# A change to a kernel

A Trainium2 kernel in raw Bass. Each change is traced through the code before it is run; then its result is given, and at the end why.

## The inputs

From the reference program:

~~~python
D_MODEL = 1024
BATCH = 1
SEQ = 256
DEPTH = 2
N_A = DEPTH // 2
N_B = DEPTH - N_A
CONV_W = 3
D_FF = 2816
N_HEADS = 16
N_KV_GROUPS = 4
HPG = N_HEADS // N_KV_GROUPS
HEAD_DIM = 64
CMP_LEN = 32
CMP_STRIDE = 16
CMP_HIDDEN = 128
SLC_LEN = 64
N_SEL = 16
WINDOW = 512
Q_BLOCK = 128
BAND = WINDOW + Q_BLOCK
N_BUCKETS = 32
MAX_DISTANCE = 128
N_KV_SLOTS = 6
EPS = 1e-6
NEG = -1e30
kernel_name = 'yoco_shortconv_nsa_hybrid'
_drawn_inputs = setup_inputs
def setup_inputs(seed: int = 0) -> dict:
    key = jax.random.key(seed)
    k = jax.random.split(key, 20)
    def nrm(kk, shape, scale):
        return jax.random.normal(kk, shape, jnp.float32) * scale
    def gain(kk, shape):
        return 1.0 + 0.02 * jax.random.normal(kk, shape, jnp.float32)
    d, f, hd = D_MODEL, D_FF, N_HEADS * HEAD_DIM
    return {
        'x': nrm(k[0], (BATCH, SEQ, d), 1.0),
        'mix_norm': gain(k[1], (DEPTH, d)),
        'a_w_in': nrm(k[2], (N_A, d, 3 * d), d ** -0.5),
        'a_conv': nrm(k[3], (N_A, CONV_W, d), CONV_W ** -0.5),
        'a_w_out': nrm(k[4], (N_A, d, d), d ** -0.5),
        'ffn_norm': gain(k[5], (DEPTH, d)),
        'ffn_up': nrm(k[6], (DEPTH, d, 2 * f), d ** -0.5),
        'ffn_conv': nrm(k[7], (DEPTH, CONV_W, 2 * f), CONV_W ** -0.5),
        'ffn_down': nrm(k[8], (DEPTH, f, d), f ** -0.5),
        'kv_norm': gain(k[9], (d,)),
        'w_kv': nrm(k[10], (d, N_KV_SLOTS * N_KV_GROUPS * HEAD_DIM), d ** -0.5),
        'cmp_pe': nrm(k[11], (2, CMP_LEN, HEAD_DIM), 0.1),
        'cmp_w1': nrm(k[12], (2, CMP_LEN * HEAD_DIM, CMP_HIDDEN), (CMP_LEN * HEAD_DIM) ** -0.5),
        'cmp_b1': nrm(k[13], (2, CMP_HIDDEN), 0.02),
        'cmp_w2': nrm(k[14], (2, CMP_HIDDEN, HEAD_DIM), CMP_HIDDEN ** -0.5),
        'b_w_qg': nrm(k[15], (N_B, d, hd + 3 * N_HEADS), d ** -0.5),
        'b_w_o': nrm(k[16], (N_B, hd, d), hd ** -0.5),
        'rel_bias': nrm(k[17], (N_BUCKETS, N_HEADS), 0.5),
        'final_norm': gain(k[18], (d,)),
    }
def setup_inputs(seed=0):
    import zlib
    import numpy as np
    out = dict(_drawn_inputs(seed))
    spreads = {}
    factors = {'ffn_norm': 3.358, 'kv_norm': 8.0, 'cmp_pe': 11.04, 'cmp_b1': 47.85, 'final_norm': 8.418}
    for name, (base, spread) in spreads.items():
        noise = np.random.default_rng([zlib.crc32(name.encode()), seed]).standard_normal(out[name].shape)
        drawn = base * np.exp(spread * noise) if base else spread * noise
        out[name] = jnp.asarray(drawn.astype(out[name].dtype))
    for name, factor in factors.items():
        out[name] = (out[name] * factor).astype(out[name].dtype)
    return out
~~~

## The kernel

This version passes the check below. Parts that the changes do not touch are left out, as marked.

~~~python
import math
from contextlib import ExitStack
import numpy as np
import concourse.bass as bass
from concourse import mybir
ALU = mybir.AluOpType
ACT = mybir.ActivationFunctionType
F32 = mybir.dt.float32
F32R = mybir.dt.float32r
P = 128
D = 1024
T = 256
KT = D // P
F = 2816
FU = F // P
AU = D // P
HEADS = 16
# ... lines 18 to 20 left out
CL, CS = 32, 16
NC = (T - CL) // CS + 1
BUCKETS = 32
# ... lines 24 to 26 left out
PW = 1024
# ... lines 28 to 34 left out
GAIN = {"mix0": 0, "ffn0": 1, "kv": 2, "mix1": 3, "ffn1": 4, "final": 5}
B_ORDER = ([("val", t) for t in range(4)] + [("cmp", t) for t in range(4)] + [("key", t) for t in range(4)]
           + [("w1", 0), ("gate", 0), ("w1", 1), ("q", 0), ("w1", 2), ("q", 1), ("w1", 3)] + [("q", t) for t in range(2, 8)]
           + [("o", t) for t in range(8)])
NB = len(B_ORDER)
# ... lines 40 to 46 stand in the diff
def q_index(t):
    return B_ORDER.index(("q", t))
NC0 = (P - CL) // CS + 1
def plan_pieces():
    order = [("a", "up", u, c) for u in range(AU) for c in range(3)]
    order += [("f0", "up", u, c) for u in range(FU) for c in range(2)]
    order += [("b", "up", b, 0) for b in range(NB)]
    order += [("f1", "up", u, c) for u in range(FU) for c in range(2)]
# ... lines 55 to 57 left out
    for keys in (order, downs):
        used, turns = {}, {}
        for n, key in enumerate(keys):
            st, kind, u, c = key
            if kind == "up":
                slot = {"a": 3 * (u % 2) + c, "b": (u + 2) % 6}.get(st, 2 * (u % 3) + c)
            else:
                slot = UP_SLOTS + (u % 3 if st != "a" else {AU - 2: 2, AU - 1: 0}.get(u, u % 2))
# ... lines 66 to 69 left out
def bucket_of(dist):
    half = BUCKETS // 2
# ... lines 72 to 81 left out
def build(nc, xT, xt, par, final, hot, rel, a_up, a_down, f_up, f_down, b_up, b_down, scratch, out):
    piece = plan_pieces()
    ctx = ExitStack()
    with ctx:
        def sb(name, shape, dt=F32):
            return ctx.enter_context(nc.sbuf_tensor(name, shape, dt))
# ... lines 88 to 95 stand in the diff
        w_lo = sb("w_lo", [P, UP_SLOTS + DOWN_SLOTS, PW], F32R)
        staged = sb("staged", [P, UP_SLOTS + 1, PW])
        bias = sb("bias", [P, HEADS, T])
        x_first = bias[:, 0:KT, :]
        y = sb("y", [P, 2, 16 * 4 * NC], F32R)
        y_hi, y_lo = y[:, 0, :], y[:, 1, :]
        params = sb("params", [P, NPAR])
        rstd = sb("rstd", [P, T])
        sums = sb("sums", [P, 6])
        ones = sb("ones", [P, P])
        ident = sb("ident", [P, P])
        eps = sb("eps", [P, 1])
        vc = sb("vc", [2 * 32, 2, 2 * HD])
        WORK = 8736
        work = sb("work", [P, WORK])
        def part(at, n, rows=P):
            return work[0:rows, at:at + n]
        shifted = part(0, 3 * 2 * 258).rearrange("p (r c t) -> p r c t", r=3, c=2)
# ... lines 114 to 119 stand in the diff
        rows_sb = part(5440, 384, HEADS)
        rstd2 = part(5840, T)
        tokens = part(0, 2048).rearrange("p (j g t) -> p j g t", j=2, g=GROUPS)
        block_in = part(2048, 16 * 4 * NC)
        gelu = part(3008, 5 * 120).rearrange("p (k n) -> p k n", k=5)
        gateT = part(3616, T, 3 * HEADS)
        HW = 3 * T
        ends_soft = part(0, 2 * 4 * 32).rearrange("p (r k h n) -> p r k h n", r=2, k=2, h=2)
# ... lines 128 to 146 left out
        rstd_t = sb("rstd_t", [P, 4])
        tiny = sb("tiny", [P, 12])
        psum = ctx.enter_context(nc.psum_tensor("bank", [P, 8, 512], F32))
        bank = [psum[:, i, :] for i in range(8)]
        landed = [sem(f"landed{s}") for s in range(UP_SLOTS + 1)]
        x_landed = [sem(f"x_landed{b}") for b in range(4)]
        par_landed, hot_landed, bias_landed = sem("par_landed"), sem("hot_landed"), sem("bias_landed")
        hi_up, lo_up, used_up = sem("hi_up"), sem("lo_up"), sem("used_up")
        hi_down, lo_down, used_down = sem("hi_down"), sem("lo_down"), sem("used_down")
        scaled, tapped, convolved, silued, y_done, y_hi_done, y_lo_done = (
            {s: sem(f"{n}_{s}") for s in ("a", "f0", "f1")}
            for n in ("scaled", "tapped", "convolved", "silued", "y_done", "y_hi_done", "y_lo_done"))
        acc_done, x_new = sem("acc_done"), sem("x_new")
        gx_hi_done, gx_lo_done = sem("gx_hi_done"), sem("gx_lo_done")
# ... lines 161 to 167 stand in the diff
        rows_stored = sem("rows_stored")
        b_evacuated, tokens_shifted, block_done = sem("b_evacuated"), sem("tokens_shifted"), sem("block_done")
        block_hi_done, block_lo_done = sem("block_hi_done"), sem("block_lo_done")
        vals_done, gate_read, gate_exp, gate_turned, gate_step, gate_done = (
            sem("vals_done"), sem("gate_read"), sem("gate_exp"), sem("gate_turned"), sem("gate_step"), sem("gate_done"))
        pre_gelu, gelu_step, gelu_tanh, hidden_done = sem("pre_gelu"), sem("gelu_step"), sem("gelu_tanh"), sem("hidden_done")
        cmp_mm, cmp_done = sem("cmp_mm"), sem("cmp_done")
        scored, biased, exped = sem("scored"), sem("biased"), sem("exped")
        recipd, weighted, normed, normed_far = sem("recipd"), sem("weighted"), sem("normed"), sem("normed_far")
        turned0, turned1, probs0, probs1 = sem("turned0"), sem("turned1"), sem("probs0"), sem("probs1")
        headed, o_hi_done, o_lo_done = sem("headed"), sem("o_hi_done"), sem("o_lo_done")
        zeroed = sem("zeroed")
        out_done, stored = sem("out_done"), sem("stored")
        NORM = {"a": 0, "f0": 1, "b": 2, "f1": 3, "end": 4}
        GAIN_OF = {"a": "mix0", "f0": "ffn0", "b": "kv", "f1": "ffn1"}
# ... lines 183 to 187 left out
        PER = {"a": 2, "f0": 6, "f1": 6}
        def gain(name, kt):
            at = PAR["gains"] + GAIN[name] * KT + kt
            return params[:, at:at + 1]
        def tap(st, c, i, k, which):
            if st == "a":
                at = PAR["a_taps"] + 3 * k + which + 3 * PER[st] * i
            else:
                at = PAR["f_taps"] + 3 * ((int(st[1]) * 2 + c) * FU + k) + which + 3 * PER[st] * i
            return params[:, bass.ds(at, 1)]
        def piece_of(st, kind, k, c):
            return piece[(st, kind, k, c)]
        def before(q, st, kind):
            if st[0] == "f" and kind == "down":
                return max(-1 if q["prev"] is None else q["prev"], q["n"] - DOWN_SLOTS)
# ... lines 203 to 209 stand in the diff
        ACC = {"a": 4, "f0": 0, "b": 0, "f1": 4}
# ... lines 211 to 216 stand in the diff
        def turned_x(st, kt):
            return bank[TURNED[st] + kt % 4][:, kt // 4 * T:(kt // 4 + 1) * T]
        def q_bank(t):
            return bank[{0: 2, 1: 4, 2: 5}.get(t, 7)][:, 0:T]
        block = ctx.enter_context(nc.Block())
        @block.sync
        def _(sp):
            def load(st, kind, k, c, i=0):
# ... lines 225 to 228 left out
                if kind == "up":
                    if q["prev"] is not None:
                        sp.wait_ge(lo_up, q["prev"] + 1 + move)
# ... lines 232 to 269 left out
            ups("f0", 0)
            load("a", "down", AU - 2, 0)
            ups("f0", 1)
# ... lines 273 to 290 left out
                    ups("f1", 0)
                    ups("f1", 1)
# ... lines 293 to 318 left out
                nc.gpsimd.tensor_tensor(w_lo[:, q["slot"], :], staged[:, min(q["slot"], UP_SLOTS), :],
                                        w_hi[:, q["slot"], :].bitcast(F32), ALU.subtract).then_inc(lo, 1)
# ... lines 321 to 356 left out
        def _(act):
# ... lines 358 to 364 left out
            def lead(st, kind, k, c, i=0):
                q = piece_of(st, kind, k, c)
                move = stride(st, kind) * i
                s = min(q["slot"], UP_SLOTS)
                hi, used = (hi_up, used_up) if kind == "up" else (hi_down, used_down)
                if kind == "up":
                    act.wait_ge(landed[s], 16 * q["turn"] + (32 if st[0] == "f" else 16) * i)
                else:
                    act.wait_ge(landed[s], 16 * (q["n"] + 1) + 16 * move)
                last = before(q, st, kind)
                if last is not None and last >= 0:
                    act.wait_ge(used, last + 1 + move)
                n = 8 * 3 * HEADS if st == "b" and B_ORDER[k][0] == "gate" else PW
                nc.scalar.activation(w_hi[:, q["slot"], 0:n], staged[:, s, 0:n], ACT.Copy).then_inc(hi, 1)
            def square(t, cols, at):
                nc.scalar.activation(squares[:, cols], x[:, t, cols], ACT.Square,
                                     accum_out=sums[:, at:at + 1]).then_inc(squared, 1)
            def norm_a():
                act.wait_ge(par_landed, 16)
                for b in range(4):
                    act.wait_ge(x_landed[b], 16)
                    for kt in (2 * b, 2 * b + 1):
                        nc.scalar.activation(gx_hi[:, kt, :], x_first[:, kt, :], ACT.Copy,
                                             scale=gain(GAIN_OF["a"], kt)).then_inc(gx_hi_done, 1)
# ... lines 389 to 394 left out
                for t in range(2):
                    if t:
                        act.wait_ge(squared, 1)
                    square(t, slice(0, D), t)
                act.wait_ge(squared, 2)
                nc.scalar.activation(rstd_t[:, 2:4], sums[:, 0:2], ACT.Sqrt, bias=eps[:], scale=1.0 / D).then_inc(deviated, 1)
                for c in range(3):
                    lead("a", "up", 1, c)
# ... lines 403 to 429 stand in the diff
                ring = 2 if st == "a" else 3
                r = k % ring
                u = k + PER[st] * i
                early, middle, late = ahead
                for q in early:
                    lead(*q)
                if st != "a":
                    act.wait_ge(used_up, piece_of(st, "up", k, 1)["n"] + 1 + stride(st, "up") * i)
                    nc.scalar.activation(shifted[:, r, :, 2:2 + T], pair_of(st, k, 1), ACT.Copy).then_inc(lo_read[st], 1)
                for c in range(1 if st == "a" else 2):
                    if c == 0:
                        act.wait_ge(scaled[st], u + 1)
                    nc.scalar.activation(conv[:, r, c, :], shifted[:, r, c, 2:2 + T], ACT.Copy,
                                         scale=tap(st, c, i, k, 2)).then_inc(tapped[st], 1)
# ... lines 444 to 453 left out
                nc.scalar.activation(y_hi[:, r * T:(r + 1) * T], conv[:, r, 1, :], ACT.Copy).then_inc(y_hi_done[st], 1)
# ... lines 455 to 480 left out
            for b, (what, t) in enumerate(B_ORDER):
                if b in (6, 8):
                    j = b // 2 - 3
                    act.wait_ge(b_evacuated, 2 * j + 2)
                    nc.scalar.activation(tokens[HD:P, j, :, 0:T - 1], tokens[0:HD, j, :, 1:T], ACT.Copy).then_inc(tokens_shifted, 1)
                if b in (10, 12):
                    j = 0 if b == 10 else 1
                    act.wait_ge(block_done, j + 1)
                    if j:
                        act.wait_ge(used_up, UB + B_ORDER.index(("key", 3)) + 1)
                    nc.scalar.activation(blocks[j][:, 0, :], block_in, ACT.Copy).then_inc(block_hi_done, 1)
                if what == "val" and t == 3:
                    act.wait_ge(used_up, UB + b + 1)
                    for k in range(2):
                        nc.scalar.activation(vals[:, k, :], bank[k][:], ACT.Copy).then_inc(vals_done, 1)
# ... lines 496 to 498 left out
                if (what, t) == ("q", 2):
                    act.wait_ge(gelu_step, 3)
                    nc.scalar.activation(gelu[:, 3, :], gelu[:, 2, :], ACT.Tanh, scale=math.sqrt(2 / math.pi)).then_inc(gelu_tanh, 1)
# ... lines 502 to 512 left out
            def keep_turned(h):
# ... lines 514 to 516 left out
                nc.scalar.activation(probsT[:, h % 2, 0:512], bank[4][:], ACT.Copy).then_inc(probs0, 1)
            def lead_heads(i):
                act.wait_ge(headed, i + 1)
                nc.scalar.activation(gx_hi[:, i, :].rearrange("p (k t) -> p k t", k=2), backwards(bank[6][:, 0:T]),
                                     ACT.Copy).then_inc(o_hi_done, 1)
            exps(0)
            exps(1)
            for i in range(HEADS // 2):
                for h in (2 * i, 2 * i + 1):
                    keep_turned(h)
                    if h + 2 < HEADS:
                        exps(h + 2)
# ... lines 529 to 535 stand in the diff
            norm("end")
        @block.vector
        def _(dve):
            def rest(st, kind, k, c, i=0):
                q = piece_of(st, kind, k, c)
                move = stride(st, kind) * i
                s = min(q["slot"], UP_SLOTS)
                hi, lo = (hi_up, lo_up) if kind == "up" else (hi_down, lo_down)
# ... lines 544 to 547 left out
                nc.vector.tensor_tensor(w_lo[:, q["slot"], 0:n], staged[:, s, 0:n], w_hi[:, q["slot"], 0:n].bitcast(F32),
                                        ALU.subtract).then_inc(lo, 1)
            def norm_a():
                dve.wait_ge(par_landed, 16)
                for kt in range(KT):
                    dve.wait_ge(gx_hi_done, kt + 1)
                    dve.wait_ge(x_landed[kt // 2], 16)
                    nc.vector.scalar_tensor_tensor(gx_lo[:, kt, :], x_first[:, kt, :], gain(GAIN_OF["a"], kt),
                                                   gx_hi[:, kt, :].bitcast(F32), ALU.mult, ALU.subtract).then_inc(gx_lo_done, 1)
# ... lines 557 to 561 left out
                nc.vector.reciprocal(rstd_t[:, 0:2], rstd_t[:, 2:4]).then_inc(rstd_done, 1)
                for c in range(3):
                    rest("a", "up", 1, c)
                dve.wait_ge(rstd_spread, 1)
                nc.vector.tensor_copy(rstd[:], bank[5][:, 0:T]).then_inc(rstd_ready, 1)
                dve.wait_ge(rstd_ready, 1)
                nc.vector.tensor_tensor(rstd2, rstd[:], rstd[:], ALU.mult).then_inc(rstd_ready, 1)
                dve.wait_ge(rstd_ready, 2)
            def residual(st, b):
                k = NORM[st]
                if b < 3:
                    dve.wait_ge(acc_done, 3 * (k - 1) + b + 1)
                else:
                    done, n = LAST_PIECE[st]
                    dve.wait_ge(done, n + 1)
                xb = x[:, b // 2, b % 2 * 512:b % 2 * 512 + 512]
                nc.vector.tensor_tensor(xb, xb, bank[ACC_BEFORE[st] + b][:], ALU.add).then_inc(x_new, 1)
            def half(st, t):
                k = NORM[st]
                dve.wait_ge(squared, 4 * k - 2 + 2 * t + 1)
                nc.vector.tensor_scalar(sums[:, 4 + t:5 + t], sums[:, 2 * t:2 * t + 1], 1.0 / D, EPS, ALU.mult, ALU.add).then_inc(halved, 1)
            def inverse(st, t):
                k = NORM[st]
                dve.wait_ge(deviated, 2 * k - 1 + t + 1)
                nc.vector.reciprocal(rstd_t[:, t:t + 1], rstd_t[:, 2 + t:3 + t]).then_inc(rstd_done, 1)
# ... lines 587 to 616 stand in the diff
                        dve.wait_ge(gq_hi_done, 8)
                        for kt in range(KT):
                            nc.vector.scalar_tensor_tensor(gq_lo[:, kt, :], turned_x(st, kt), gain("mix1", kt), gq_hi[:, kt, :].bitcast(F32),
                                                           ALU.mult, ALU.subtract).then_inc(gq_lo_done, 1)
            def step(st, k, ahead, i=0):
                ring = 2 if st == "a" else 3
                r = k % ring
                u = k + PER[st] * i
                early, middle, late = ahead
                if st == "a":
                    last = piece_of(st, "up", k, 2)
                    dve.wait_ge(used_up, last["n"] + 1 + stride(st, "up") * i)
                    nc.vector.tensor_tensor(shifted[:, r, 1, 2:2 + T], bank[2 * r][:, 0:T], rstd[:], ALU.mult)
                    nc.vector.tensor_tensor(conv[:, r, 1, :], bank[2 * r][:, T:2 * T], rstd2, ALU.mult).then_inc(convolved[st], 1)
                    dve.wait_ge(convolved[st], 3 * u + 1)
                    nc.vector.tensor_tensor(shifted[:, r, 0, 2:2 + T], bank[2 * r + 1][:, 0:T], conv[:, r, 1, :],
                                            ALU.mult).then_inc(scaled[st], 1)
                    halves, per, off = 1, 3, 1
                else:
                    dve.wait_ge(lo_read[st], u + 1)
                    nc.vector.tensor_tensor(shifted[:, r, :, 2:2 + T], pair_of(st, k, 0), shifted[:, r, :, 2:2 + T],
                                            ALU.add).then_inc(scaled[st], 1)
# ... lines 639 to 641 left out
                for c in range(halves):
                    dve.wait_ge(tapped[st], halves * u + c + 1)
                    nc.vector.scalar_tensor_tensor(conv[:, r, c, :], shifted[:, r, c, 1:1 + T], tap(st, c, i, k, 1),
                                                   conv[:, r, c, :], ALU.mult, ALU.add).then_inc(convolved[st], 1)
                for c in range(halves):
                    dve.wait_ge(convolved[st], per * u + off + c + 1)
                    nc.vector.scalar_tensor_tensor(conv[:, r, c, :], shifted[:, r, c, 0:T], tap(st, c, i, k, 0),
                                                   conv[:, r, c, :], ALU.mult, ALU.add).then_inc(convolved[st], 1)
# ... lines 650 to 652 left out
                if st == "a":
                    nc.vector.tensor_tensor(conv[:, r, 1, :], conv[:, r, 0, :], shifted[:, r, 1, 2:2 + T],
                                            ALU.mult).then_inc(y_done[st], 1)
                else:
                    dve.wait_ge(silued[st], u + 1)
                    nc.vector.tensor_tensor(conv[:, r, 1, :], conv[:, r, 0, :], conv[:, r, 1, :],
                                            ALU.mult).then_inc(y_done[st], 1)
# ... lines 660 to 831 left out
        def _(pe):
            def three(out_ap, whi, wlo, xhi, xlo, start, stop):
                nc.tensor.matmul(out_ap, whi, xhi, start=start, stop=False, skip_group_check=True)
                nc.tensor.matmul(out_ap, whi, xlo, start=False, stop=False, skip_group_check=True)
                return nc.tensor.matmul(out_ap, wlo, xhi, start=False, stop=stop, skip_group_check=True)
            def product(q, dst, xh, xl, first, move=0, fresh=None, hi_sem=None):
                s = q["slot"]
                pe.wait_ge(lo_up, q["n"] + 1 + move)
                for kt in range(KT):
                    if fresh is not None:
                        pe.wait_ge(fresh, hi_sem + kt + 1)
                    mm = three(dst, w_hi[:, s, kt * P:kt * P + P], w_lo[:, s, kt * P:kt * P + P],
                               xh[:, kt, :], xl[:, kt, :], first and kt == 0, kt == KT - 1)
# ... lines 845 to 852 stand in the diff
                if k >= 2:
                    pe.wait_ge(scaled["a"], k - 1 + PER["a"] * i)
                for c in range(3):
# ... lines 856 to 891 stand in the diff
                    mm = three(bank[acc + b], yh[:, t], yl[:, t], w_hi[:, s, h], w_lo[:, s, h], first, last)
                    if last and b < 3:
                        mm.then_inc(acc_done, 1)
                return mm
            def down(st, k, i=0):
                ring = 2 if st == "a" else 3
                r = k % ring
                q = piece_of(st, "down", k, 0)
                pe.wait_ge(y_lo_done[st], k + 1 + PER[st] * i)
# ... lines 901 to 903 left out
                share(ACC[st], first, last, q["slot"], y_hi[:, r * T:(r + 1) * T], y_lo[:, r * T:(r + 1) * T]).then_inc(used_down, 1)
            def spread():
                pe.wait_ge(rstd_done, 1)
                pe.wait_ge(consts_done, 6)
                for t in range(2):
                    mm = nc.tensor.transpose(bank[5][:, t * P:t * P + P], rstd_t[:, t:t + 1].to_broadcast([P, P]), ident[:])
                mm.then_inc(rstd_spread, 1)
            def stage(st):
                if st == "a":
# ... lines 913 to 920 left out
                        down(st, k - 2)
                    with pe.Fori(1, AU // 2 - 1) as i:
                        for k in (2, 3):
                            up_a(k, i)
                            down(st, k - 2, i)
# ... lines 926 to 933 stand in the diff
                        for k in range(3, 9):
                            up_f(st, k, i)
                            down(st, k - 2, i)
                    up_f(st, FU - 1)
# ... lines 938 to 945 left out
            def queries(t):
# ... lines 947 to 950 left out
                product(piece_of("b", "up", q_index(t), 0), q_bank(t), gq_hi, gq_lo, True)
            def compressed():
                pe.wait_ge(hidden_done, 1)
                hid = gelu[:, 4, :]
                w2 = params[:, PAR["w2"]:PAR["w2"] + 2 * HD]
                nc.tensor.matmul(bank[6][0:HD, 128:188], w2[:, 0:HD], hid[:, 0:60], start=True, stop=True)
                for g in range(GROUPS):
                    at = 32 * (g % 2)
# ... lines 959 to 966 stand in the diff
                if what in ("cmp", "key"):
                    if (what, t) == ("key", 0):
                        pe.wait_ge(vals_done, 2)
                    product(q, pair_bank(b), gx_hi, gx_lo, b % 2 == 0)
                    continue
                if what == "q":
# ... lines 973 to 976 left out
                    if t == 0:
                        pe.wait_ge(gate_exp, 1)
                        for k in range(2):
                            mm = nc.tensor.transpose(bank[7][:, T + 3 * HEADS * k:T + 3 * HEADS * (k + 1)],
                                                     gateT[:, k * P:k * P + P], ident[0:3 * HEADS, 0:3 * HEADS])
                        mm.then_inc(gate_turned, 1)
                    if t == 3:
# ... lines 984 to 998 stand in the diff
                    if t % 2 == 0:
                        pe.wait_ge(block_lo_done, j + 1)
                    for i8 in range(8):
                        i = 8 * (t % 2) + i8
                        nc.tensor.matmul(hidden[j][:, 0:120].rearrange("p (a n) -> p a n", a=2), w_hi[:, s, i8 * P:i8 * P + P],
                                         blocks[j][:, :, 60 * i:60 * i + 60], start=i == 0, stop=i == 15, skip_group_check=True)
                        mm = nc.tensor.matmul(hidden[j][:, 0:60], w_lo[:, s, i8 * P:i8 * P + P],
                                              blocks[j][:, 0, 60 * i:60 * i + 60], start=False, stop=i == 15, skip_group_check=True)
                elif what == "gate":
                    pe.wait_ge(gq_lo_done, 8)
                    for kt in range(KT):
                        mm = three(bank[7][0:3 * HEADS, 0:T], w_hi[:, s, 48 * kt:48 * kt + 48], w_lo[:, s, 48 * kt:48 * kt + 48],
                                   gq_hi[:, kt, :], gq_lo[:, kt, :], kt == 0, kt == KT - 1)
                mm.then_inc(used_up, 1)
            def scores(i):
# ... lines 1014 to 1026 left out
                for p in range(2):
                    mm = nc.tensor.matmul(bank[2 * p + 1][:, P:P + NC + T], far[p], keysT[rows[p], a, 0:NC + T], start=True, stop=True)
                mm.then_inc(scored, 1)
            def turn(g):
# ... lines 1031 to 1035 left out
                for n, at in enumerate((slc0, slc1, win0, win1)):
                    mm = nc.tensor.transpose(bank[4][:, n * P:n * P + P], soft[:, g % 4, at:at + P], ident[:])
                mm.then_inc(turned0, 1)
                if g >= 1:
                    pe.wait_ge(probs1, g)
                for n, at in enumerate((slc1, win1)):
                    mm = nc.tensor.transpose(bank[5][:, n * P:n * P + P], soft[:, g % 4, at + P:at + T], ident[:])
                if g % 2:
                    if g == 1:
                        pe.wait_ge(zeroed, 4)
                    for n in range(2):
                        both = ends_soft[:, g // 2 % 2, n].rearrange("p h n -> p (h n)")
                        mm = nc.tensor.transpose(bank[5][0:2 * 32, T + n * P:T + n * P + P], both, ident[:])
                mm.then_inc(turned1, 1)
            def attend(i):
                pe.wait_ge(probs0, 2 * i + 2)
                pe.wait_ge(probs1, 2 * i + 2)
                if i >= 1:
                    pe.wait_ge(o_lo_done, i)
# ... lines 1055 to 1057 left out
                for p in range(2):
                    nc.tensor.matmul(dst[p], slc[p][:, 0], probsT[:, p, 0:T], start=True, stop=False, skip_group_check=True)
                for p in range(2):
                    nc.tensor.matmul(dst[p], win[p][:, 0], probsT[:, p, T:2 * T], start=False, stop=False, skip_group_check=True)
                for p in range(2):
                    nc.tensor.matmul(dst[p][:, P:T], slc[p][:, 1], probsT[:, p, 512:640], start=False, stop=False, skip_group_check=True)
                for p in range(2):
# ... lines 1065 to 1070 stand in the diff
                pe.wait_ge(o_lo_done, i + 1)
                q = piece_of("b", "up", O_FIRST + i, 0)
                pe.wait_ge(lo_up, q["n"] + 1)
                share(ACC["b"], i == 0, i == 7, q["slot"], gx_hi[:, i, :], gx_lo[:, i, :]).then_inc(used_up, 1)
            pe.wait_ge(cmp_done, 1)
# ... lines 1076 to 1088 left out
            project(0)
            attend(HEADS // 2 - 2)
            project(1)
            turn(HEADS - 2)
            project(2)
# ... lines 1094 to 1101 stand in the diff
LEAD_AFTER = {3: 5, 5: 6, 11: 7}
NEAR, FAR_AND_ENDS = (2, 4), (3, 5, 0, 1)
def head_of(e):
    i, p = e // 2, e % 2
    return (2 * (i // HPG) + p) * HPG + i % HPG
# ... lines 1107 to 1110 left out
def UPS(st, k, i=0):
# ... lines 1112 to 1115 left out
    up = UPS("a", k + 2, i)
    return up[:1], up[1:], [("a", "down", k, 0, i)]
def AHEAD_F(st, k, i=0):
    up = UPS(st, k + 2, i)
# ... lines 1120 to 1122 left out
WHILE_O = B_PIECES(NB - 2, NB) + UPS("f1", 0) + UPS("f1", 1)
def kernel(x, mix_norm, a_w_in, a_conv, a_w_out, ffn_norm, ffn_up, ffn_conv, ffn_down, kv_norm, w_kv, cmp_pe,
# ... lines 1125 to 1128 left out
    tiles = lambda w, n: c(np.asarray(w).reshape(KT, P, n, P).transpose(2, 1, 0, 3)).reshape(n, P, PW)
# ... lines 1130 to 1141 left out
    val = np.concatenate([kv[:, 3], kv[:, 5]], 1).reshape(4, 2, P, 512).transpose(0, 2, 1, 3).reshape(4, P, PW)
    w1 = np.asarray(cmp_w1).reshape(2, 2, 8, P, P).transpose(0, 1, 3, 2, 4).reshape(4, P, PW)
# ... lines 1144 to 1166 left out
~~~

## The check

Each version is built for the chip and then run in the instruction-level simulator with its race detector on. The run must end, and the outputs must be finite and agree with the reference within bounds. A version can fail by a data race, a semaphore race, a deadlock, NaN or inf, wrong values, a read of memory that it has not written, or a refusal by the build. The simulator fills memory that was never written with NaN and refuses most reads of bytes that still belong to an earlier tile.

## Change 1, to the kernel above

~~~diff
--- before.py
+++ after.py
@@ -40,7 +40,6 @@
 UP_SLOTS, DOWN_SLOTS = 6, 3
 AHEAD = 6
 WARM = 18
-KEEP_WARM = 5
 O_FIRST = B_ORDER.index(("o", 0))
 Q_BEFORE = 5
 Q_RING = 6
@@ -88,8 +87,8 @@
         def sem(name):
             return ctx.enter_context(nc.semaphore(name))
         x = sb("x", [P, 2, D])
-        gx = sb("gx", [P, 2, KT * T], F32R)
-        gx_hi, gx_lo = (gx[:, n, :].rearrange("p (k t) -> p k t", k=KT) for n in range(2))
+        gx = sb("gx", [P, KT, 2 * T], F32R)
+        gx_hi, gx_lo = (gx[:, :, n * T:(n + 1) * T] for n in range(2))
         gq_hi = sb("gq_hi", [P, KT, T], F32R)
         gq_lo = sb("gq_lo", [P, KT, T], F32R)
         w_hi = sb("w_hi", [P, UP_SLOTS + DOWN_SLOTS, PW], F32R)
@@ -114,6 +113,7 @@
         conv = part(1548, 3 * 2 * T).rearrange("p (r c t) -> p r c t", r=3, c=2)
         squares = part(3084, 1024)
         xn = part(4400, 2 * D).rearrange("p (t a b n) -> p t a b n", t=2, a=2, b=4)
+        x_parts = x[:].rearrange("p t (a b n) -> p t a b n", a=2, b=4)
         final_row = part(6448, D)
         hot_sb = part(4400, 512, BUCKETS + 1)
         table_sb = part(5424, HEADS, BUCKETS + 1)
@@ -161,7 +161,8 @@
         gq_hi_done, gq_lo_done = sem("gq_hi_done"), sem("gq_lo_done")
         x_td_landed, final_landed = sem("x_td_landed"), sem("final_landed")
         squared, halved, deviated, rstd_done = sem("squared"), sem("halved"), sem("deviated"), sem("rstd_done")
-        rstd_spread, rstd_ready, xn_done, x_turned = sem("rstd_spread"), sem("rstd_ready"), sem("xn_done"), sem("x_turned")
+        rstd_spread, rstd_ready, xn_done, xn_far, x_turned = (
+            sem(n) for n in ("rstd_spread", "rstd_ready", "xn_done", "xn_far", "x_turned"))
         lo_read = {s: sem(f"lo_read_{s}") for s in ("f0", "f1")}
         padded = sem("padded")
         consts_done, table_done, rows_done, rows_copied = sem("consts_done"), sem("table_done"), sem("rows_done"), sem("rows_copied")
@@ -203,7 +204,7 @@
             return q["prev"]
         def stride(st, kind):
             return {"a": {"up": 6, "down": 2}}.get(st, {"up": 12, "down": 6})[kind]
-        blocks = [y[:], gx[:, :, 0:16 * 4 * NC]]
+        blocks = [y[:], gx[:].rearrange("p k m -> p (k m)").rearrange("p (n m) -> p n m", n=2)[:, :, 0:16 * 4 * NC]]
         hidden = [bank[6], bank[3]]
         def pair_bank(b):
             return bank[{2: 2, 3: 3, 4: 0, 5: 1}[b // 2]][:, b % 2 * T:(b % 2 + 1) * T]
@@ -211,6 +212,8 @@
         UP = {"a": 0, "f0": 4, "f1": 0}
         TURNED = {"f0": 0, "b": 4, "f1": 4}
         ACC_BEFORE = {"f0": ACC["a"], "b": ACC["f0"], "f1": ACC["b"], "end": ACC["f1"]}
+        def split_of(st, t, kt):
+            return 16 * NORM[st] - 8 + 8 * t + kt + 1
         def pair_of(st, k, n):
             at = UP[st] + 2 * (k % 2)
             return psum[:, at:at + 2, n * T:(n + 1) * T]
@@ -403,27 +406,47 @@
             def norm(st, meanwhile=()):
                 k = NORM[st]
                 preload(ACT.Sqrt)
-                for t in range(2):
-                    for h in range(2):
-                        act.wait_ge(x_new, 4 * (k - 1) + 2 * t + h + 1)
-                        square(t, slice(h * 512, h * 512 + 512), 2 * t + h)
+                def root(t):
                     act.wait_ge(squared, 4 * k - 2 + 2 * t + 2)
                     act.wait_ge(halved, 2 * (k - 1) + t + 1)
                     nc.scalar.activation(rstd_t[:, 2 + t:3 + t], sums[:, 2 * t + 1:2 * t + 2], ACT.Sqrt, bias=sums[:, 4 + t:5 + t],
                                          scale=1.0 / D).then_inc(deviated, 1)
+                def squares_of(b):
+                    act.wait_ge(x_new, 4 * (k - 1) + b + 1)
+                    if b >= 2:
+                        act.wait_ge(squared, 4 * k - 2 + b - 1)
+                    square(b // 2, slice(b % 2 * 512, b % 2 * 512 + 512), b)
+                def turned_half(t):
+                    act.wait_ge(rstd_done, 2 * k + t)
+                    nc.scalar.activation(xn[:, t, :, 3, :], x_parts[:, t, :, 3, :], ACT.Copy, scale=rstd_t[:, t:t + 1]).then_inc(xn_far, 1)
+                    cols = slice(t * P, t * P + P)
+                    for kt in range(KT):
+                        act.wait_ge(x_turned, 8 * (k - 1) + 4 * t + kt % 4 + 1)
+                        if kt >= 4:
+                            act.wait_ge(gx_lo_done, split_of(st, t, kt - 4))
+                        nc.scalar.activation(gx_hi[:, kt, cols], turned_x(st, kt)[:, cols], ACT.Copy,
+                                             scale=gain(GAIN_OF[st], kt)).then_inc(gx_hi_done, 1)
+                squares_of(0)
+                squares_of(1)
+                root(0)
                 if st == "end":
+                    squares_of(2)
+                    squares_of(3)
+                    root(1)
                     return
-                for kt in range(KT):
-                    act.wait_ge(x_turned, 4 * (k - 1) + kt % 4 + 1)
-                    if kt >= 4:
-                        act.wait_ge(gx_lo_done, 8 * k + kt - 3)
-                    nc.scalar.activation(gx_hi[:, kt, :], turned_x(st, kt), ACT.Copy, scale=gain(GAIN_OF[st], kt)).then_inc(gx_hi_done, 1)
+                turned_half(0)
+                if st == "f1":
+                    lead(*WHILE_O[-1])
+                squares_of(2)
+                squares_of(3)
+                root(1)
+                turned_half(1)
                 if st[0] == "f":
                     preload(ACT.Silu)
                 for n, q in enumerate(meanwhile):
                     lead(*q)
                     if st == "b" and n == 0:
-                        act.wait_ge(gx_lo_done, 8 * k + 8)
+                        act.wait_ge(gx_lo_done, split_of(st, 1, KT - 1))
                         for kt in range(KT):
                             nc.scalar.activation(gq_hi[:, kt, :], turned_x(st, kt), ACT.Copy, scale=gain("mix1", kt)).then_inc(gq_hi_done, 1)
             def step(st, k, ahead, i=0):
@@ -529,7 +552,7 @@
                     if h in LEAD_AFTER:
                         lead("b", "up", q_index(LEAD_AFTER[h]) + AHEAD, 0)
                 lead_heads(i)
-            for q in WHILE_O:
+            for q in WHILE_O[:-1]:
                 lead(*q)
             norm("f1", meanwhile=SOON("f1"))
             stage("f1", [])
@@ -587,30 +610,47 @@
                 dve.wait_ge(rstd_done, 2 * k - 1 + t + 1)
             def norm(st, meanwhile=()):
                 k = NORM[st]
-                for b in range(3):
-                    residual(st, b)
+                def scale(t):
+                    inverse(st, t)
+                    for c in range(3):
+                        nc.vector.tensor_scalar(xn[:, t, :, c, :], x_parts[:, t, :, c, :], rstd_t[:, t:t + 1], None, ALU.mult).then_inc(xn_done, 1)
+                def rests(t):
+                    cols = slice(t * P, t * P + P)
+                    for kt in range(KT):
+                        dve.wait_ge(gx_hi_done, split_of(st, t, kt))
+                        nc.vector.scalar_tensor_tensor(gx_lo[:, kt, cols], turned_x(st, kt)[:, cols], gain(GAIN_OF[st], kt),
+                                                       gx_hi[:, kt, cols].bitcast(F32), ALU.mult, ALU.subtract).then_inc(gx_lo_done, 1)
+                def finals(t):
+                    for h in range(2):
+                        xb = x[:, t, h * 512:h * 512 + 512]
+                        nc.vector.scalar_tensor_tensor(xb, xb, rstd_t[:, t:t + 1], final_row[:, h * 512:h * 512 + 512],
+                                                       ALU.mult, ALU.mult).then_inc(out_done, 1)
+                residual(st, 0)
+                residual(st, 1)
                 half(st, 0)
-                residual(st, 3)
+                if st == "end":
+                    residual(st, 2)
+                    residual(st, 3)
+                    inverse(st, 0)
+                    dve.wait_ge(final_landed, 16)
+                    finals(0)
+                    half(st, 1)
+                    inverse(st, 1)
+                    finals(1)
+                    return
+                if st == "f1":
+                    scale(0)
+                    residual(st, 2)
+                    rests(0)
+                    residual(st, 3)
+                else:
+                    residual(st, 2)
+                    scale(0)
+                    residual(st, 3)
+                    rests(0)
                 half(st, 1)
-                for t in range(2):
-                    inverse(st, t)
-                    if st == "end":
-                        if t == 0:
-                            dve.wait_ge(final_landed, 16)
-                        for h in range(2):
-                            xb = x[:, t, h * 512:h * 512 + 512]
-                            nc.vector.scalar_tensor_tensor(xb, xb, rstd_t[:, t:t + 1], final_row[:, h * 512:h * 512 + 512],
-                                                           ALU.mult, ALU.mult).then_inc(out_done, 1)
-                        continue
-                    x_t = x[:, t, :].rearrange("p (a b n) -> p a b n", a=2, b=4)
-                    for c in range(4):
-                        nc.vector.tensor_scalar(xn[:, t, :, c, :], x_t[:, :, c, :], rstd_t[:, t:t + 1], None, ALU.mult).then_inc(xn_done, 1)
-                if st == "end":
-                    return
-                for kt in range(KT):
-                    dve.wait_ge(gx_hi_done, 8 * k + kt + 1)
-                    nc.vector.scalar_tensor_tensor(gx_lo[:, kt, :], turned_x(st, kt), gain(GAIN_OF[st], kt),
-                                                   gx_hi[:, kt, :].bitcast(F32), ALU.mult, ALU.subtract).then_inc(gx_lo_done, 1)
+                scale(1)
+                rests(1)
                 for n, q in enumerate(meanwhile):
                     rest(*q)
                     if st == "b" and n == 0:
@@ -845,8 +885,7 @@
                 mm.then_inc(used_up, 1)
             def both(out_ap, s, kt, start, stop):
                 cols = slice(kt * P, kt * P + P)
-                nc.tensor.matmul(out_ap.rearrange("p (a t) -> p a t", a=2), w_hi[:, s, cols], gx[:, :, kt * T:kt * T + T],
-                                 start=start, stop=False, skip_group_check=True)
+                nc.tensor.matmul(out_ap, w_hi[:, s, cols], gx[:, kt, :], start=start, stop=False, skip_group_check=True)
                 return nc.tensor.matmul(out_ap[:, 0:T], w_lo[:, s, cols], gx_hi[:, kt, :], start=False, stop=stop, skip_group_check=True)
             def up_a(k, i=0):
                 fresh = (gx_lo_done, 0) if k == 0 else (None, None)
@@ -856,36 +895,79 @@
                     dst = bank[2 * (k % 2) + c // 2][:, c % 2 * T:(c % 2 + 1) * T]
                     product(piece_of("a", "up", k, c), dst, gx_hi, gx_lo, c % 2 == 0, stride("a", "up") * i, *fresh)
             def up_f(st, k, i=0):
-                pe.wait_ge(scaled[st], k - 1 + PER[st] * i)
+                if k >= 2:
+                    pe.wait_ge(scaled[st], k - 1 + PER[st] * i)
                 for c in range(2):
                     q = piece_of(st, "up", k, c)
                     pe.wait_ge(lo_up, q["n"] + 1 + stride(st, "up") * i)
                     for kt in range(KT):
                         mm = both(bank[UP[st] + 2 * (k % 2) + c], q["slot"], kt, kt == 0, kt == KT - 1)
                     mm.then_inc(used_up, 1)
-            def turn_x(st):
+            def turn_x(st, t):
                 k = NORM[st]
-                pe.wait_ge(x_new, 4 * (k - 1) + 1)
-                for n in range(KEEP_WARM):
-                    nc.tensor.matmul(bank[ACC_BEFORE[st]][:, 0:P], ones[:], ones[:], start=True, stop=True)
-                for t in range(2):
-                    for c in range(4):
-                        pe.wait_ge(xn_done, 8 * (k - 1) + 4 * t + c + 1)
-                        for a in range(2):
-                            mm = nc.tensor.transpose(turned_x(st, 4 * a + c)[:, t * P:t * P + P], xn[:, t, a, c, :], ident[:])
-                        if t == 1:
-                            mm.then_inc(x_turned, 1)
-            def together_f(st):
-                for k in range(2):
+                if t:
+                    pe.wait_ge(gx_lo_done, split_of(st, 0, KT - 1))
+                for c in range(4):
+                    if c == 3:
+                        pe.wait_ge(xn_far, 2 * (k - 1) + t + 1)
+                    else:
+                        pe.wait_ge(xn_done, 6 * (k - 1) + 3 * t + c + 1)
+                    for a in range(2):
+                        mm = nc.tensor.transpose(turned_x(st, 4 * a + c)[:, t * P:t * P + P], xn[:, t, a, c, :], ident[:])
+                    mm.then_inc(x_turned, 1)
+            def wide_half(st, k, c, t, kt):
+                out_ap, x_ap = (ap.rearrange("p (a t) -> p a t", a=2)[:, :, t * P:t * P + P]
+                                for ap in (bank[UP[st] + 2 * k + c], gx[:, kt, :]))
+                s = piece_of(st, "up", k, c)["slot"]
+                nc.tensor.matmul(out_ap, w_hi[:, s, kt * P:kt * P + P], x_ap, start=t == 0 and kt == 0, stop=False,
+                                 skip_group_check=True)
+            def narrow(st, k, c):
+                s = piece_of(st, "up", k, c)["slot"]
+                for kt in range(KT):
+                    mm = nc.tensor.matmul(bank[UP[st] + 2 * k + c][:, 0:T], w_lo[:, s, kt * P:kt * P + P], gx_hi[:, kt, :],
+                                          start=False, stop=kt == KT - 1, skip_group_check=True)
+                mm.then_inc(used_up, 1)
+            def units_0_1(st):
+                def split_up(k, c):
+                    pe.wait_ge(lo_up, piece_of(st, "up", k, c)["n"] + 1)
+                split_up(0, 0)
+                split_up(0, 1)
+                for kt in range(KT):
+                    pe.wait_ge(gx_lo_done, split_of(st, 0, kt))
                     for c in range(2):
-                        pe.wait_ge(lo_up, piece_of(st, "up", k, c)["n"] + 1)
+                        wide_half(st, 0, c, 0, kt)
+                pe.wait_ge(x_new, 4 * NORM[st])
+                split_up(1, 0)
                 for kt in range(KT):
-                    pe.wait_ge(gx_lo_done, 8 * NORM[st] + kt + 1)
-                    for k in range(2):
-                        for c in range(2):
-                            mm = both(bank[UP[st] + 2 * k + c], piece_of(st, "up", k, c)["slot"], kt, kt == 0, kt == KT - 1)
-                            if kt == KT - 1:
-                                mm.then_inc(used_up, 1)
+                    wide_half(st, 1, 0, 0, kt)
+                turn_x(st, 1)
+                split_up(1, 1)
+                for kt in range(KT):
+                    wide_half(st, 1, 1, 0, kt)
+                for kt in range(KT):
+                    pe.wait_ge(gx_lo_done, split_of(st, 1, kt))
+                    for c in range(2):
+                        wide_half(st, 0, c, 1, kt)
+                for c in range(2):
+                    narrow(st, 0, c)
+                for c in range(2):
+                    for kt in range(KT):
+                        wide_half(st, 1, c, 1, kt)
+                    narrow(st, 1, c)
+            def values(tt):
+                for t in range(4):
+                    q = piece_of("b", "up", B_ORDER.index(("val", t)), 0)
+                    pe.wait_ge(lo_up, q["n"] + 1)
+                    if tt == 0 and t == 3:
+                        turn_x("b", 1)
+                    for kk in range(2):
+                        kt = 2 * t + kk
+                        pe.wait_ge(gx_lo_done, split_of("b", tt, kt))
+                        mm = three(bank[tt][:], gx_hi[:, kt, tt * P:tt * P + P], gx_lo[:, kt, tt * P:tt * P + P],
+                                   w_hi[:, q["slot"], kk * 512:kk * 512 + 512], w_lo[:, q["slot"], kk * 512:kk * 512 + 512],
+                                   kt == 0, kt == KT - 1)
+                    if tt == 1:
+                        mm.then_inc(used_up, 1)
             def share(acc, first, last, s, yh, yl):
                 for b in range(4):
                     t, h = slice(b // 2 * P, b // 2 * P + P), slice(b % 2 * 512, b % 2 * 512 + 512)
@@ -926,8 +1008,9 @@
                     down(st, AU - 2)
                     down(st, AU - 1)
                 else:
-                    turn_x(st)
-                    together_f(st)
+                    if st == "f0":
+                        turn_x(st, 0)
+                    units_0_1(st)
                     up_f(st, 2)
                     down(st, 0)
                     with pe.Fori(0, ROUNDS) as i:
@@ -959,8 +1042,10 @@
                     mm = nc.tensor.matmul(bank[6][at:at + NC, 256 + HD * g:256 + HD * g + HD], hid[:, 60 + NC * g:60 + NC * g + NC],
                                           w2[:, HD:2 * HD], start=True, stop=True)
                 mm.then_inc(cmp_mm, 1)
-            turn_x("b")
-            for b in range(0, q_index(Q_BEFORE - 1) + 1):
+            turn_x("b", 0)
+            values(0)
+            values(1)
+            for b in range(4, q_index(Q_BEFORE - 1) + 1):
                 what, t = B_ORDER[b]
                 q = piece_of("b", "up", b, 0)
                 s = q["slot"]
@@ -984,15 +1069,7 @@
                         compressed()
                     continue
                 pe.wait_ge(lo_up, q["n"] + 1)
-                if what == "val":
-                    for tt in range(2):
-                        for kk in range(2):
-                            kt = 2 * t + kk
-                            pe.wait_ge(gx_lo_done, 8 * NORM["b"] + kt + 1)
-                            mm = three(bank[tt][:], gx_hi[:, kt, tt * P:tt * P + P], gx_lo[:, kt, tt * P:tt * P + P],
-                                       w_hi[:, s, kk * 512:kk * 512 + 512], w_lo[:, s, kk * 512:kk * 512 + 512],
-                                       kt == 0, kt == KT - 1)
-                elif what == "w1":
+                if what == "w1":
                     j = t // 2
                     if t == 0:
                         pe.wait_ge(gq_lo_done, 8)
@@ -1065,6 +1142,26 @@
                     nc.tensor.matmul(dst[p][:, P:T], win[p][:, 1], probsT[:, p, 640:768], start=False, stop=False, skip_group_check=True)
                 nc.tensor.matmul(bank[6][:, 0:T], vc[:, a, :], ends_T, start=False, stop=True,
                                  skip_group_check=True).then_inc(headed, 1)
+            def last_projections():
+                tiles = [(i, piece_of("b", "up", O_FIRST + i, 0)) for i in (5, 6, 7)]
+                def part(i, q, t, h):
+                    cols, ws = slice(t * P, t * P + P), slice(h * 512, h * 512 + 512)
+                    return three(bank[ACC["b"] + 2 * t + h], gx_hi[:, i, cols], gx_lo[:, i, cols], w_hi[:, q["slot"], ws],
+                                 w_lo[:, q["slot"], ws], False, i == 7)
+                for i, q in tiles:
+                    pe.wait_ge(o_lo_done, i + 1)
+                    pe.wait_ge(lo_up, q["n"] + 1)
+                    for h in range(2):
+                        mm = part(i, q, 0, h)
+                        if i == 7:
+                            mm.then_inc(acc_done, 1)
+                for i, q in tiles:
+                    mm = part(i, q, 1, 0)
+                mm.then_inc(acc_done, 1)
+                for i, q in tiles:
+                    part(i, q, 1, 1).then_inc(used_up, 1)
+                    if i == 5:
+                        turn_x("f1", 0)
             def project(i):
                 if i == 0:
                     pe.wait_ge(biased, HEADS)
@@ -1094,8 +1191,8 @@
             turn(HEADS - 1)
             project(3)
             attend(HEADS // 2 - 1)
-            for i in range(4, 8):
-                project(i)
+            project(4)
+            last_projections()
             stage("f1")
 SPANS = [None, None, (0, P), (P, T), (P + T, P), (2 * P + T, T)]
 Q_CYCLE = {0: 6, 5: 7}
~~~

### Trace

1. Hunks in order.
- KEEP_WARM goes. `gx` becomes [P, KT, 2T], with hi in columns 0:256 and lo in 256:512 of each kt.
- `x_parts` views x, `xn_far` is a new semaphore, `blocks[1]` is re-cut from flat gx, and `split_of` numbers 16 splits per norm.
- ACT norm runs by token half and writes the c = 3 parts of xn. The last WHILE_O lead moves into norm f1.
- DVE norm runs by half, with f1 in its own order.
- PE: `both` loses its rearrange; `turn_x` takes t; `units_0_1`, `values` and `last_projections` are new. Banks TURNED, UP and ACC are touched.

2. Does the new gx layout keep the operands? `both` streams `gx[:, kt, :]`, 512 contiguous columns, hi then lo, into a full bank, so hi lands in 0:256 as before. `blocks[1]` flattens to 4096 and takes 0:960 and 2048:3008. These now hit kt 0, 1, 4 and 5, and the ACT write waits `used_up` for key 3, the last gx product of that stage. Size is unchanged at 4096 words per partition.

3. Counters, k = 1, 2, 3.
- norm_a leaves `gx_hi_done` and `gx_lo_done` at 8. Each norm adds 16; split_of(f0,0,0) = 9, split_of(f0,1,7) = 24, split_of(b,0,0) = 25.
- `x_turned` gains 4 per turn_x call, 8 per norm; ACT waits `8*(k-1)+4*t+kt%4+1`, so 1..4 then 5..8.
- `xn_done` gains 3 per half, waited as `6*(k-1)+3*t+c+1`. `xn_far` gains 1 per half.
- `rstd_done` is 1 after norm_a, and ACT waits 2k+t, so 2 and 3 in f0.
- `squared` is 2 after norm_a, then four per norm, and the waits for b = 2 and 3 are 4k-1 and 4k.
All agree, and each visible counter of this set has one incrementing engine.

4. Is there a collision on the turned banks? Tile kt sits in bank TURNED + kt%4. PE writes both a of bank c before incrementing, then moves to bank c+1. ACT at kt = 4 returns to bank 0 only after `act.wait_ge(gx_lo_done, split_of(st, t, kt - 4))`, when DVE has left it. DVE at kt waits for ACT's kt. For half 1, PE first waits split_of(st,0,7), so neither reader remains. The gq reads in b wait for split_of(b,1,7). No pair shares a bank at one time.

5. Are the `has_written` bits right in units_0_1? Only `t == 0 and kt == 0` starts. Under the Trainium skill's PSUM page that clears the bank's bits, so half 1's first non-start matmul overwrites its disjoint columns and later ones add. `narrow` on columns 0:256 comes after both halves of its bank. Unit 0 gives `used_up` for c = 0, 1, then unit 1 does, which is the piece order.

6. Do the UP banks still hold unread sums? For f1, UP = 0 and ACC["b"] = 0. Unit 0 writes banks 0 and 1, read by residual 0 and 1. `gx_lo_done` for half 0 descends from x_new 1 and 2. Unit 1 writes banks 2 and 3 after `pe.wait_ge(x_new, 4 * NORM[st])` = 12, so residual 3 is done. f0 is the same shape with banks 4 to 7.

7. `values`: bank 0 for tt = 0, bank 1 for tt = 1. Residuals 0 and 1 of b precede any gx_lo of half 0. Four `used_up` increments come in tt = 1, so ACT's wait at val 3 stays right. turn_x("b",1) sits behind lo_up of val 3. Were val 3 led only in norm b's `meanwhile`, ACT could not reach it before x_turned of half 1, and PE would stall. Slots of val 0..3 are 2, 3, 4, 5, freed by f0 units 19 and 20, so leads before the norm are possible; the lead lists are left out.

8. last_projections. acc_done: i = 7, t = 0 gives two, the t = 1, h = 0 pass gives one, three as before. used_up comes for o5, o6, o7 in order. turn_x("f1",0) follows o5's increment and writes banks 4 to 7, whose attention readers ended before o_lo_done 8.
Does ACT overwrite live o values? turned_half(0) writes gx_hi[:, kt, 0:128]; what remains on PE is part(6,1,1) and part(7,1,1), which read columns 128:256. The lo side is alike. Half 1 is written only after turn_x(st,1), queued after them, and the Trainium skill says matmuls complete in program order.

9. Deadlock around f1.
- o5, o6, o7 are b 30, 31, 32 in slots 2, 3, 4. f1 (1,0) takes slot 2 and (1,1) slot 3.
- ACT's `WHILE_O[:-1]` ends with (1,0), needing o5's used_up, which PE gives before turn_x.
- ACT then squares, roots, and awaits rstd_done from DVE `scale(0)`, which precedes residual 2. xn_done and xn_far let turn_x go.
- `rests(0)` and ACT's eight copies finish; o6 and o7 follow on PE.
- ACT leads (1,1) after o6's increment; residual 3 follows o7; half 1 proceeds. PE asks for (1,1) after turn_x(st,1).
This closes if the w_lo subtraction of (1,1) is not ahead of norm f1 in DVE's queue. If DVE ran `rest` over all WHILE_O first, it would wait for a hi_up that ACT gives only after DVE's own reciprocal. The code handing that piece to DVE or GpSimd is left out. GpSimd has a subtraction of the same form ending in `.then_inc(lo, 1)`, so the printed text does not force the cycle.

10. Deadlock in f0 and b: residual 3 is before rests(0), but PE's last down comes before turn_x(st,0), so it is reachable. In f0, split_up(1,0) precedes turn_x(st,1); it needs that piece led before the norm's `meanwhile`. Its slot 2 was freed by a's unit 6, early enough.

11. xn writers. ACT's parts start at 4784 and 5296 (t = 0), 5808 and 6320 (t = 1), 128 wide, disjoint from DVE's c = 0..2. Those at 5808 overlap rstd2 at 5840, last read by DVE in stage a; ACT waits rstd_done, given after those reads fed y, acc_done and x_new. final_row starts at 6448, where xn ends. In f1 scale(0) starts after head 7's o values, so all attention reads of work are over. Copy with a [P,1] scale is the form already used for gains.

12. End norm: ACT squares 0, 1, roots, then squares 2, 3, roots; DVE adds all residuals, inverts 0, writes finals(0). x of half 0 is written in place after `deviated`, past ACT's squares. out_done is still four, in the same order. sums and rstd_t columns differ per half.

13. Weighing: counters, bits, banks and the column split in gx all close. The riskiest new access is ACT's write of gx_hi half 0 while PE still projects o6 and o7; `cols = slice(t * P, t * P + P)` on both sides closes it. What remains is a possible hang if unseen queue order places (1,1) or val 3 wrongly, which the printed lines do not show. Forecast: it should pass, with deadlock the main alternative.

Verdict before the run: it passes the check (chance of passing: 75 in 100).

### Result

The version passed the check. It also gave the right result on a Trainium2 chip.

## Why change 1 passed

A near version deadlocked:

~~~text
DeadlockException: Deadlock detected!
simulate(): machine quiescent with 52 timeline(s) still parked — deadlock:
  core 0 I-1731: parked on SemWait { wait: SyncWait { sync_type: semaphore, id: 116, ant_name: Some("used_up"), wait_mode: sem_ge_imm, wait_value: Some(100), wait_reg: None }, receive_overhead_ns: 8 }
  core 0 I-3512: parked on SemWait { wait: SyncWait { sync_type: semaphore, id: 149, ant_name: Some("squared"), wait_mode: sem_ge_imm, wait_value: Some(11), wait_reg: None }, receive_overhead_ns: 7 }
[cut]
~~~

From that version to this one:

~~~diff
--- before.py
+++ after.py
@@ -436,4 +436,6 @@
                     return
                 turned_half(0)
+                if st == "f1":
+                    lead(*WHILE_O[-1])
                 squares_of(2)
                 squares_of(3)
@@ -551,5 +553,5 @@
                         lead("b", "up", q_index(LEAD_AFTER[h]) + AHEAD, 0)
                 lead_heads(i)
-            for q in WHILE_O:
+            for q in WHILE_O[:-1]:
                 lead(*q)
             norm("f1", meanwhile=SOON("f1"))
~~~

It holds because ACT leads the last piece of `WHILE_O`, f1 unit 1, c = 1, only after `turned_half(0)`. `B_ORDER` has 33 entries and 24 + 44 = 68 up pieces come before it, so o6 is piece 99. It sits in slot (31 + 2) % 6 = 3, which f1 unit 1, c = 1 takes next. That lead therefore waits for `used_up` 100.

In `last_projections`, PE gives 99 after `part(5, q, 1, 1)`, then runs `turn_x("f1", 0)`, and only then gives 100. `turn_x` waits for `xn_done` and `xn_far`. Both need `rstd_done`, which needs ACT's squares.

In the near version ACT ran `for q in WHILE_O:` before the norm, so its last lead stood ahead of those squares. The message fits: a timeline, likely ACT's lead, is parked on `used_up` 100. Another is parked on `squared` 11 = 4 * 3 - 2 + 1, which is DVE's `half("f1", 0)`; ACT's `squares_of(2)` asks for the same value, but ACT has not come that far. So ACT waits for PE, PE for DVE and DVE for ACT.

`for q in WHILE_O[:-1]:` now stops at f1 (1,0), which needs only 99. `lead(*WHILE_O[-1])` comes after `turned_half(0)`, which waits for `x_turned`, so PE has passed the transposes. The deciding rule is that each engine takes its waits in queue order. The slot formula is printed; the helper `UPS` is left out, but the 100 in the message agrees.

The trace in hindsight. The forecast was right. Step 9 decided it and holds the links of the real cycle: slot 3, o6's increment and the moved lead. The only cycle that it spells out is another one, through DVE's `rest`.

Step 6 is false in "`gx_lo_done` for half 0 descends from x_new 1 and 2": in f1, 4 * (3 - 1) + b + 1 gives 9 and 10. Its 12 is right. Step 9 is loose in "`rests(0)` and ACT's eight copies finish; o6 and o7 follow on PE": PE's remaining parts follow only `turn_x("f1", 0)` and wait for neither. Step 11 is false in "after head 7's o values": the index 7 there is the last of eight pairs of heads, since `o_lo_done` counts pairs. None of these slips alters the verdict.

Steps 7 and 10 rested on left-out lead lists, and step 9 on the unseen engine that subtracts f1 (1,1). The pass settles that none of these hangs in the simulator, and the stated chip run gave the right result.

To carry over. When a consumer's matmuls are split around a transpose that needs another engine's norm, recount which slot release each lead queued before that norm waits for, and check that the release is issued ahead of the transpose.
